# A change to a kernel

A Trainium2 kernel in raw Bass for eight cores. Each change is traced through the code before it is run; then its result is given, and at the end why.

## The inputs

From the reference program:

~~~python
D_MODEL = 1024
BATCH = 16
SEQ = 256
DEPTH = 1
DEC_BATCH = 8
DEC_SEQ = 2048
PAST_LEN = 256
GRID_W = 64
HEAD_DIM = 64
NA_HEADS = 8
NA_ROWS = 8
NA_COLS = 16
SWA_HEADS = 8
SWA_KV_HEADS = 2
SWA_GROUPS = SWA_HEADS // SWA_KV_HEADS
SWA_WINDOW = 128
BLOCK = 128
FFN_DIM = 2816
ROPE_BASE = 10000.0
EPS = 1e-6
NEG_INF = -1e30
N_MOD = 9
NA_WIDTH = NA_HEADS * HEAD_DIM
SWA_Q_WIDTH = SWA_HEADS * HEAD_DIM
SWA_KV_WIDTH = SWA_KV_HEADS * HEAD_DIM
IN_SPLITS = (NA_WIDTH, 2 * NA_WIDTH, 3 * NA_WIDTH,
             3 * NA_WIDTH + SWA_Q_WIDTH,
             3 * NA_WIDTH + SWA_Q_WIDTH + SWA_KV_WIDTH,
             3 * NA_WIDTH + SWA_Q_WIDTH + 2 * SWA_KV_WIDTH)
IN_COLS = IN_SPLITS[-1] + 2 * D_MODEL
def setup_inputs(seed: int = 0) -> dict:
    key = jax.random.key(seed)
    ks = jax.random.split(key, 32)
    nrm = lambda k, shape, s: jax.random.normal(k, shape, jnp.float32) * s
    D, F = D_MODEL, FFN_DIM
    return {
        "x_prompt": nrm(ks[0], (BATCH, SEQ, D), 1.0),
        "x_sample": nrm(ks[1], (DEC_BATCH, DEC_SEQ, D), 1.0),
        "cache_na_k": nrm(ks[2], (DEC_BATCH, DEPTH, PAST_LEN, NA_HEADS, HEAD_DIM), 1.0),
        "cache_na_v": nrm(ks[3], (DEC_BATCH, DEPTH, PAST_LEN, NA_HEADS, HEAD_DIM), 1.0),
        "cache_swa_k": nrm(ks[4], (DEC_BATCH, DEPTH, PAST_LEN, SWA_KV_HEADS, HEAD_DIM), 1.0),
        "cache_swa_v": nrm(ks[5], (DEC_BATCH, DEPTH, PAST_LEN, SWA_KV_HEADS, HEAD_DIM), 1.0),
        "c": nrm(ks[6], (DEC_BATCH, D), 1.0),
        "c_ctx": nrm(ks[7], (D,), 1.0),
        "w_ada": nrm(ks[8], (DEPTH, D, N_MOD * D), 0.5 * D ** -0.5),
        "b_ada": nrm(ks[9], (DEPTH, N_MOD * D), 0.01),
        "norm_ffn1": 1.0 + nrm(ks[10], (DEPTH, D), 0.01),
        "ffn1_w_gate": nrm(ks[11], (DEPTH, D, F), D ** -0.5),
        "ffn1_w_up": nrm(ks[12], (DEPTH, D, F), D ** -0.5),
        "ffn1_w_down": nrm(ks[13], (DEPTH, F, D), F ** -0.5),
        "norm_mix": 1.0 + nrm(ks[14], (DEPTH, D), 0.01),
        "w_in": nrm(ks[15], (DEPTH, D, IN_COLS), D ** -0.5),
        "na_rel_bias": nrm(ks[16], (DEPTH, NA_HEADS, 2 * NA_ROWS - 1, 2 * NA_COLS - 1), 0.1),
        "swa_sink": nrm(ks[17], (DEPTH, SWA_HEADS), 0.5),
        "w_branch_na": nrm(ks[18], (DEPTH, NA_WIDTH, D), NA_WIDTH ** -0.5),
        "w_branch_swa": nrm(ks[19], (DEPTH, SWA_Q_WIDTH, D), SWA_Q_WIDTH ** -0.5),
        "w_out": nrm(ks[20], (DEPTH, D, D), D ** -0.5),
        "norm_ffn2": 1.0 + nrm(ks[21], (DEPTH, D), 0.01),
        "ffn2_w_gate": nrm(ks[22], (DEPTH, D, F), D ** -0.5),
        "ffn2_w_up": nrm(ks[23], (DEPTH, D, F), D ** -0.5),
        "ffn2_w_down": nrm(ks[24], (DEPTH, F, D), F ** -0.5),
        "norm_final": 1.0 + nrm(ks[25], (D,), 0.01),
    }
~~~

## The kernel

This version passes the check below. Parts that the changes do not touch are left out, as marked.

~~~python
import numpy as np
from contextlib import ExitStack
import concourse.bass as bass
import concourse.mybir as mybir
from concourse.bass_utils import run_bass_kernel_spmd
F32 = mybir.dt.float32
BF16 = mybir.dt.bfloat16
AF = mybir.ActivationFunctionType
ALU = mybir.AluOpType
D = 1024
FF = 2816
NCH = 8
NF = 22
T = 2560
TS = 2048
TILE = 512
NT = 5
EPS = 1e-6
NEG = -30000.0
G = 2
NG = NF // G
LOOK = 3
SLOTS = (0, 2, 6)
HOME = (4, 0, 1, 2, 3)
ADDED = [(1, 0), (1, 1), (1, 2)] + [(2, t) for t in range(1, 5)] + [(3, t) for t in range(4)]
COLS = ((0, 24), (9, 31), (25, 31), (41, 23))
SEGS = (("n01", 0, 8, (0, 1), 0), ("n23", 0, 8, (2, 3), 0), ("t01", 0, 8, (0, 1), 1), ("t23", 0, 8, (2, 3), 1),
        ("b01", 0, 8, (0, 1), 2), ("b23", 0, 8, (2, 3), 2), ("above", 8, 4, (0, 1, 2, 3), 0), ("below", -3, 3, (0, 1, 2, 3), 0))
SEG_N = {s[0]: s[2] * sum(COLS[b][1] for b in s[3]) for s in SEGS}
SEG_AT = {}
for _s in SEGS:
    SEG_AT[_s[0]] = sum(SEG_N[n] for n in SEG_AT)
BIAS_N = sum(SEG_N.values()) + 1
class Use:
    def __init__(self, b, need, full, done):
        self.b, self.need, self.full, self.done = b, need, full, done
        self.step = None
class Banks:
    def __init__(self):
        self.freed, self.filled, self.turn = [0] * 8, [0] * 8, {}
    def take(self, b, readers=1):
        u = Use(b, self.freed[b], self.filled[b] + 1, self.freed[b] + readers)
        self.freed[b] += readers
        self.filled[b] += 1
        return u
    def ring(self, name, ids, readers=1):
        i = self.turn.get(name, 0)
        self.turn[name] = i + 1
        return self.take(ids[i % len(ids)], readers)
class Step:
    def __init__(self, br, c, kind, t, n, **more):
        self.br, self.c, self.kind, self.t, self.n = br, c, kind, t, n
        self.m = more.get("m", 0)
        self.g, self.row0, self.seg = more.get("g", 0), more.get("row0", 0), more.get("seg")
        self.parts = more.get("parts", ())
        self.first = self.final = False
        self.no = self.bias_no = self.unit = None
        self.slot, self.prev = 0, None
def steps_of(br, c):
    out = []
    for t in range(4):
        own = [Step(br, c, "ctx", t, TILE, m=m) for m in range(2)]
        if br == 0:
            pre = "t" if t == 0 else "b" if t == 3 else "n"
            for half in ("01", "23"):
                own.append(Step(br, c, "na", t, SEG_N[pre + half], g=t, row0=0, seg=pre + half))
            if t > 0:
                own.append(Step(br, c, "na", t, SEG_N["above"], g=t - 1, row0=0, seg="above"))
            if t < 3:
                own.append(Step(br, c, "na", t, SEG_N["below"], g=t + 1, row0=5, seg="below"))
        else:
            for m, pair in enumerate(((4 * t + 1, 4 * t - 1), (4 * t + 2, 4 * t + 4), (4 * t, 4 * t + 3))):
                parts = [(mb, max(4 * t, mb - 1), min(4 * t + 3, mb + 1)) for mb in pair if 0 <= mb < 16]
                own.append(Step(br, c, "band", t, sum(128 * (n1 - n0 + 1) for _, n0, n1 in parts), parts=parts, m=m))
        own.insert(3, own.pop(1))
        own[0].first = own[-1].final = True
        out += own
    own = [Step(br, c, "pr", 4, TILE, m=m) for m in range(2)]
    own[0].first = own[-1].final = True
    return out + own
def build():
    nc = bass.Bass("TRN2", target_bir_lowering=False)
    def din(name, shape):
        return nc.dram_tensor(name, shape, F32, kind="ExternalInput").ap()
    def dout(name, shape):
        return nc.dram_tensor(name, shape, F32, kind="ExternalOutput").ap()
# ... lines 87 to 110 left out
    scrX = nc.dram_tensor("scrX", [NT, 128, 4096], F32).ap()
    B = Banks()
    u_ada, u_st, u_pj, gu, dn, u_mg, u_wo = {}, {}, {}, {}, {}, {}, {}
    plan = []
    def ada(piece):
        u_ada[piece] = B.take(7)
        plan.append(("ada", piece))
        if piece >= 4 and piece + 3 < 18:
            plan.append(("ld_ada", piece + 3))
    def norm(n, t):
        u_st[n, t] = B.take(7)
        plan.append(("st", n, t))
    def proj(*key):
        readers = 2 if key in stores else 1
        u_pj[key] = B.ring("pj", range(6), readers)
        plan.append(("pj",) + key)
    def down(ph, g, t, dc):
        dn[ph, g, t, dc] = B.ring("dn", (4, 5, 6))
        plan.append(("dn", ph, g, t, dc))
        if t == 4 and dc == 7 and g + 2 < NG:
            plan.append(("ld_d", ph, g + 2))
    def squares(n, t, cs=range(NCH)):
        plan.append(("sq", n, t, cs))
    def scale(n, t, cs=range(NCH)):
        plan.append(("nm", n, t, cs))
    def out_proj(t, sq=None, nm=None):
        for dc in range(NCH):
            u_wo[t, dc] = B.ring("gu", range(4))
            plan.append(("wo", t, dc))
            if nm:
                scale(*nm, range(dc, dc + 1))
            at0 = 0 if sq in ADDED else 2
            if sq and dc in (at0, at0 + 2):
                squares(*sq, range(2 * (dc - at0), 2 * (dc - at0) + 4))
        if sq:
            norm(*sq)
    stores = {}
    for blk in range(16, 20):
        stores["vn", 0, blk] = len(stores)
    for c in range(4):
        stores["kn", c, 4] = len(stores)
    stores["vs", 0, 4] = len(stores)
    stores["ks", 0, 4] = len(stores)
    FIRST = [(g, t) for t in range(NT) for g in range(2)]
    MIDDLE = [(g, t) for g in range(2, NG - 2) for t in range(NT)]
    LAST = ([(9, 0), (9, 1), (10, 0), (9, 2), (10, 1), (9, 3), (10, 2), (9, 4), (10, 3), (10, 4)],
            [(9, 0), (9, 1), (10, 0), (10, 1), (9, 2), (10, 2), (9, 3), (10, 3), (9, 4), (10, 4)])
    SQ = {0: {(0, 1): (0, 2), (1, 1): (0, 3), (1, 2): (0, 4), (10, 1): (1, 0), (10, 2): (1, 1), (10, 3): (1, 2)},
          2: {(1, 0): (2, 2), (1, 1): (2, 3), (1, 2): (2, 4), (9, 2): (3, 0), (9, 3): (3, 1), (9, 4): (3, 2), (10, 4): (3, 3)}}
    NM = {0: {(1, 1): (0, 2), (0, 2): (0, 3, 0), (1, 2): (0, 3, 4), (0, 3): (0, 4, 0), (1, 3): (0, 4, 4), (9, 3): (1, 0, 0), (10, 2): (1, 0, 4), (9, 4): (1, 1, 0),
              (10, 3): (1, 1, 4), (10, 4): (1, 2)},
          2: {(0, 0): (2, 1), (0, 1): (2, 2, 0), (1, 1): (2, 2, 4), (0, 3): (2, 4, 0), (1, 3): (2, 4, 4), (10, 2): (3, 0, 0),
              (9, 3): (3, 0, 4), (10, 3): (3, 1, 0), (9, 4): (3, 1, 4), (10, 4): (3, 2)}}
    fsteps, fno = [], {}
    def feed_forward(ph):
        pend = []
        order = FIRST + MIDDLE + LAST[ph // 2]
        for k, (g, t) in enumerate(order):
            fno[ph, g, t] = len(fsteps)
            fsteps.append((ph, g, t))
            first = ph == 0 and g < 2 and t == 0
            sq, nm = SQ[ph].get((g, t)), NM[ph].get((g, t))
            soon = SQ[ph].get(order[k + 1]) if k + 1 < len(order) else None
            todo = []
            if not first:
                todo = [(*key, dc) for key in pend for dc in range(NCH)]
                pend = []
            if ph == 0 and (g, t) == (0, 1):
                pend = [todo[8][:2]]
                todo = todo[:8]
            if ph == 2 and (g, t) in ((0, 1), (0, 2)):
                out_proj(t + 2, nm=(2, 3) if t == 2 else None)
            for q in range(4):
                j, what = q // 2, ("gate", "up")[q % 2]
                gu[ph, g, t, j, what] = B.ring("gu", range(4))
                plan.append((what, ph, g, t, j))
                if q == 3 and t == 4 and g + 2 < NG:
                    plan.append(("ld_gu", ph, g + 2))
                if ph == 0 and (g, t, q) == (0, 1, 0):
                    for piece in (4, 5):
                        ada(piece)
                if ph == 0 and g > 0 and q == 3 and (t == 1 or (t == 3 and g in (2, 4))):
                    ada(6 + len([1 for p in u_ada if p >= 6]))
                if sq and sq not in ADDED and q < 2:
                    squares(*sq, range(4 * q, 4 * q + 4))
                if sq in ADDED and q == 0:
                    squares(*sq, range(6, 8))
                if soon in ADDED and q > 0:
                    squares(*soon, range(2 * q - 2, 2 * q))
                if sq and q == 3:
                    norm(*sq)
                if (ph, g, t) == (0, 1, 0) and q == 1:
                    norm(0, 1)
                if nm and len(nm) == 3:
                    scale(*nm[:2], range(nm[2] + q, nm[2] + q + 1))
                n = len(todo) // 4
                for i, (g1, t1, dc) in enumerate(todo[n * q:n * q + n]):
                    down(ph, g1, t1, dc)
                    if nm and len(nm) == 2 and i < 2:
                        scale(*nm, range(2 * q + i, 2 * q + i + 1))
                if nm and not todo:
                    scale(*nm, range(2 * q, 2 * q + 2))
                if (ph, g, t) == (0, 1, 0) and q >= 2:
                    scale(0, 1, range(4 * q - 8, 4 * q - 4))
            if (ph, g, t) == (0, 0, 0):
                squares(0, 1)
            pend.append((g, t))
        if ph == 0:
            squares(1, 3)
        for dc in range(NCH):
            down(ph, *pend[0], dc)
    for piece in range(4):
        plan.append(("ld_ada", piece))
    plan += [("ld_gu", 0, 0), ("ld_gu", 0, 1), ("ld_d", 0, 0), ("ld_ada", 4), ("ld_ada", 5), ("ld_d", 0, 1), ("ld_ada", 6)]
    squares(0, 0)
    norm(0, 0)
    for piece in range(4):
        ada(piece)
    scale(0, 0)
    feed_forward(0)
    plan.append(("mixers",))
    for t in range(NT):
        if t == 1:
            squares(1, 4)
        for b in range(4):
            proj("vn", 0, 4 * t + b)
            if t < 2 and b == 1:
                norm(1, 3 + t)
            if t == 0 and b >= 2:
                scale(1, 3, range(4 * b - 8, 4 * b - 4))
            if t == 2 and b < 2:
                scale(1, 4, range(4 * b, 4 * b + 4))
        proj("qn", 0, t)
        proj("kn", 0, t)
    before_att = list(B.freed)
    steps, units, biased, steps_end, ended = [], [], [], {}, []
    slots = {"turn": 0, 0: None, 1: None, 2: None}
    def slot(user):
        i = slots["turn"] % 3
        slots["turn"] += 1
        before, slots[i] = slots[i], user
        return SLOTS[i], before
    def fillers(keys):
        uses = []
        b, before = slot(uses)
        for j, key in enumerate(keys):
            u = B.take(b + j, 2 if key in stores else 1)
            u.step = before if isinstance(before, Step) else None
            u_pj[key] = u
            uses.append(u)
            plan.append(("pj",) + key)
    for br in range(2):
        if br == 1:
            for t in range(NT):
                fillers([("ks", 0, t), ("qs", 0, t)])
        queue = [s for c in range(4) for s in steps_of(br, c)]
        for i in range(len(queue) + LOOK):
            if i < len(queue):
                s = queue[i]
                s.no = len(steps)
                steps.append(s)
                if s.kind in ("na", "band"):
                    s.bias_no = len(biased)
                    biased.append(s)
                if s.first:
                    units.append(s)
                s.unit = len(units) - 1
                s.slot, s.prev = slot(s)
                steps_end[br, s.c] = len(steps)
                plan.append(("S", s))
            if ended:
                plan.append(("div", ended.pop(0)))
            if i >= LOOK:
                s = queue[i - LOOK]
                if s.first:
                    if br == 0:
                        fillers([("qn", s.c + 1, s.t), ("kn", s.c + 1, s.t)] if s.c < 3 else [("vs", 0, s.t)])
                    elif s.c < 3:
                        fillers([("qs", s.c + 1, s.t)])
                plan.append(("PV", s))
                if s.final:
                    ended.append(s)
        plan.append(("div", ended.pop(0)))
    for dc in range(NCH):
        for t in range(NT):
            u_mg[dc, t] = [B.ring("mg", range(4)) for _ in range(4)]
            plan.append(("mg", dc, t))
    plan += [("ld_gu", 2, 0), ("ld_gu", 2, 1), ("ld_d", 2, 0), ("ld_d", 2, 1)]
    out_proj(0)
    out_proj(1, sq=(2, 0))
    out_proj(2, sq=(2, 1), nm=(2, 0))
    feed_forward(2)
    squares(3, 4)
    scale(3, 3)
    norm(3, 4)
    scale(3, 4)
    ropes = [(p[1], p[2], p[3]) for p in plan if p[0] == "pj" and p[1] in ("qs", "ks") and p[3] < 4]
    rope_no = {r: i for i, r in enumerate(ropes)}
    def cs_load(n):
        return n // 2 if n < 8 else n - 4
    with ExitStack() as st:
        def sem(name):
            return st.enter_context(nc.semaphore(name))
        ps_full = [sem(f"ps_full{i}") for i in range(8)]
        ps_free = [sem(f"ps_free{i}") for i in range(8)]
        d_prm, d_band = sem("d_prm"), sem("d_band")
        d_x = [sem(f"d_x{i}") for i in range(NT)]
        d_ada = [sem(f"d_ada{i}") for i in range(4)]
        d_wg = [sem(f"d_wg{i}") for i in range(2)]
        d_wd = [sem(f"d_wd{i}") for i in range(2)]
        d_spill = [sem(f"d_spill{i}") for i in range(NT)]
        d_xt2 = [sem(f"d_xt2_{i}") for i in range(NT)]
        d_wvn, d_wqn, d_wsk, d_wvs = [sem(n) for n in ("d_wvn", "d_wks", "d_wqs", "d_wvs")]
        d_wqk = [sem(f"d_wqk{i}") for i in range(4)]
        d_bias = [sem(f"d_bias{i}") for i in range(2)]
        d_ck, d_cv, d_wo = sem("d_ck"), sem("d_cv"), sem("d_wo")
        d_cs = [sem(f"d_cs{i}") for i in range(2)]
        d_mg = [sem(f"d_mg{i}") for i in range(2)]
        d_kv = [sem(f"d_kv{i}") for i in range(2)]
        d_dup = [sem(f"d_dup{i}") for i in range(NT)]
        d_y = sem("d_y")
        v_set, v_sc, a_sct, a_es = [sem(n) for n in ("v_set", "v_sc", "a_sct", "a_es")]
        d_st = [sem(f"d_st{i}") for i in range(4)]
        sq_full, sq_free, sq_add = sem("sq_full"), sem("sq_free"), sem("sq_add")
        rs_exp, tm_full, h_done, fin_norm = sem("rs_exp"), sem("tm_full"), sem("h_done"), sem("fin_norm")
        s_full, l_full, p_full, p_free = sem("s_full"), sem("l_full"), sem("p_full"), sem("p_free")
        o_full, o_ev, o_ln, o_rec, y_done = [sem(n) for n in ("o_full", "o_ev", "o_ln", "o_rec", "y_done")]
        r_dve, r_mul, r_done = sem("r_dve"), sem("r_mul"), sem("r_done")
        m_done, m_sg = sem("m_done"), sem("m_sg")
        ps = st.enter_context(nc.psum_tensor("ps", [128, 8, 512], F32))
        banks = [ps[:, i, :] for i in range(8)]
        sizes = {F32: 4, BF16: 2}
        BASE = 16512
        at = [BASE]
        def put(name, shape, dt, offset=None):
            size = sizes[dt] * int(np.prod(shape[1:]))
            if offset is None:
                offset = at[0]
                at[0] += -(-size // 32) * 32
            assert offset + size <= 229344, (name, offset + size)
            return nc.alloc_sbuf_tensor_at(name, shape, dt, offset=offset)
        hT = put("hT", [128, NCH, T], BF16)
        W0 = at[0]
        wslot = [put(f"wslot{i}", [128, 6144], BF16) for i in range(2)]
        ones_b = put("ones_b", [128, 128], BF16)
        one64 = put("one64", [128, 64], BF16)
        scal = put("scal", [128, 3, 3, NCH, 2], F32)
        prm = put("prm", [128, 124], F32)
        modT = put("modT", [128, 72, 2], F32)
        scT = put("scT", [128, NCH, 2], BF16)
        es = put("es", [128, 4], F32)
        sqb = put("sqb", [128, NCH, 512], BF16)
        rstd = put("rstd", [128, 3, 512], F32)
        ada3 = put("ada3", [128, 4096], BF16, at[0])
        tmpn = put("tmpn", [128, 4, 512], F32)
        R0 = at[0]
        badaT = prm[:, 0:72]
        gains = prm[:, 72:96].rearrange("p (i c) -> p i c", i=3)
        gfin = prm[:, 96:104]
        sinks = prm[:, 120:124]
        condT = prm[:, 104:120].rearrange("p (k c) -> p c k", k=2)
        xT = put("xT", [128, NT, NCH, TILE], F32, R0)
        actb = [put(f"actb{i}", [128, 2, 512], BF16, R0 + 81920 + 2048 * i) for i in range(3)]
        sgb = [put(f"sgb{i}", [128, 512], F32, R0 + 88064 + 2048 * i) for i in range(2)]
        adas = [put(f"adas{i}", [128, 4096], BF16, R0 + 92160 + 8192 * i) for i in range(3)]
        ssum = put("ssum", [128, 512], F32, R0 + 116736)
        w_vn = put("w_vn", [128, NCH, 512], BF16, R0 + 65536)
        w_qk = [put(f"w_qk{i}", [128, NCH, 256], BF16, (R0 + 73728, W0, W0 + 20480)[i]) for i in range(3)]
        w_qs = put("w_qs", [128, NCH, 512], BF16, W0 + 4096)
        w_ks = put("w_ks", [128, NCH, 128], BF16, W0 + 12288)
        w_vs = put("w_vs", [128, NCH, 128], BF16, W0 + 16384)
        w_g = [put(f"w_g{i}", [128, 3072], BF16, W0 + (18432, 0)[i]) for i in range(2)]
        yT = put("yT", [128, NCH, T], BF16, R0)
        bias = [put(f"bias{i}", [128, 2, BIAS_N], BF16, R0 + (40960, 25600)[i]) for i in range(2)]
        qn = [put(f"qn{i}", [128, T], BF16, R0 + (81920, 56320)[i]) for i in range(2)]
        kn = [put(f"kn{i}", [128, T], BF16, R0 + (87040, 61440)[i]) for i in range(2)]
        osb = put("osb", [128, 2, 2, 512], F32, R0 + 66560)
        kvst = [rstd[:, 2, :], put("kvst", [128, 512], F32, R0 + 74752)[:]]
        vst = [put(f"vst{i}", [128, 512], F32, R0 + (56320, 58368, 20480, 22528)[i]) for i in range(4)]
        band = put("band", [128, 3, TILE], BF16, R0 + 110592)
        ropet = put("ropet", [128, 4, 512], F32, R0 + 102400)
        vn = put("vn", [128, 20, 512], BF16, R0 + 92160)
        cvn = put("cvn", [128, 2, 512], BF16, R0 + 116736)
        ckn = put("ckn", [128, 4, 256], BF16, R0 + 118784)
        cks = put("cks", [128, 2, 256], BF16, R0 + 113664)
        cvs = put("cvs", [128, 2, 128], BF16, R0 + 114688)
        vs = put("vs", [128, 20, 128], BF16, R0 + 40960)
        csT = put("csT", [128, 2, 2, TILE], F32, R0 + 81920)
        ks = put("ks", [128, 2, T], BF16, R0 + 92160)
        qs = [put(f"qs{i}", [128, T], BF16, R0 + (56320, 61440)[i]) for i in range(2)]
        mT = [put(f"mT{t}", [128, NCH, TILE], BF16, R0 + (81920, 40960, 49152, 57344, 108544)[t]) for t in range(NT)]
        wo = put("wo", [128, NCH, D], BF16, R0 + 92160)
        def tsl(t):
            return slice(t * TILE, (t + 1) * TILE)
        def kind(t):
            return 0 if t < 4 else 1
        def ffn_w(slot):
            w = wslot[slot]
            return (w[:, 0:2048].rearrange("p (c n) -> p c n", c=8), w[:, 2048:4096].rearrange("p (c n) -> p c n", c=8),
                    w[:, 4096:6144].rearrange("p (j n) -> p j n", j=G))
        def w_qk_of(c):
            return w_qk[(0, 1, 2, 1)[c]]
        def ada_w(piece):
            return ada3[:] if piece == 3 else adas[(piece - 1) % 3 if piece >= 4 else piece][:]
        def d_ada_of(piece):
            return d_ada[3] if piece == 3 else d_ada[(piece - 1) % 3 if piece >= 4 else piece]
        def adds(n, t):
            return 7 * (ADDED.index((n, t)) + 1)
        def products(i):
            return len([n for n in range(i) if divmod(n, NT) not in ADDED])
        ADA_LOADS = {p: 16 if p <= 3 else 16 * ((p - 4) // 3 + 2) for p in range(18)}
        def ffn_loads(ph, g):
            return 16 * (g // 2 + 1 + (0 if ph == 0 else (NG + 1 - g % 2) // 2))
        def grid(ap):
            return ap.rearrange("p (r c) -> p r c", c=64)
        def rects(s):
            out, off = [], 0
            _, _, nr, bs, _ = [g for g in SEGS if g[0] == s.seg][0]
            for b in bs:
                c0, ncol = COLS[b]
                out.append((b, off, nr * ncol, slice(s.row0, s.row0 + nr), slice(c0, c0 + ncol)))
                off += nr * ncol
            return out
        def s_banks(s):
            return ps[:, s.slot:s.slot + 2, 0:s.n]
        def p_tile(s):
            return sqb[:, 2 * (s.no % 4):2 * (s.no % 4) + 2, 0:s.n]
        def l_tile(s):
            return tmpn[:, 2 * (s.bias_no % 2):2 * (s.bias_no % 2) + 2, 0:s.n]
        def values(s, hh, blk):
            at0 = 128 * s.c + 64 * hh if s.br == 0 else 64 * (s.c // 2)
            if s.kind == "ctx":
                return (cvn if s.br == 0 else cvs)[:, s.m, at0:at0 + 64]
            return (vn if s.br == 0 else vs)[:, blk, at0:at0 + 64]
        def pair_keys(s, at0, n):
            if s.br == 0:
                return [kn[s.c % 2][:, at0:at0 + n]] * 2
            return [ks[:, (s.c // 2 + hh) % 2, at0:at0 + n] for hh in range(2)]
        def pe(e):
            def step_read(s):
                if s.kind in ("na", "band"):
                    e.wait_ge(l_full, s.bias_no + 1)
                else:
                    e.wait_ge(p_full, s.no + 1)
            def fill(u, pairs):
                if u.step:
                    step_read(u.step)
                if u.need:
                    e.wait_ge(ps_free[u.b], u.need)
                n = len(pairs)
                for i, (out, lhs, rhs) in enumerate(pairs):
                    mm = e.matmul(out, lhs, rhs, start=(i == 0), stop=(i == n - 1))
                mm.then_inc(ps_full[u.b], 1)
            for p in plan:
# ... lines 465 to 526 left out
                elif what == "pj":
# ... lines 528 to 539 left out
                    elif name in ("qn", "kn"):
# ... lines 541 to 543 left out
                        fill(u, [(banks[u.b], w_qk_of(i)[:, k, at0:at0 + 128], hT[:, k, tsl(t)]) for k in range(NCH)])
                    elif name in ("qs", "ks"):
                        if t == 0 and i == 0:
                            e.wait_ge(d_wqn if name == "ks" else d_wsk, 16)
                        wv = w_qs if name == "qs" else w_ks
                        fill(u, [(banks[u.b], wv[:, k, i * 128:(i + 1) * 128], hT[:, k, tsl(t)]) for k in range(NCH)])
                    else:
# ... lines 551 to 561 left out
                elif what == "S":
# ... lines 563 to 573 left out
                    if s.first:
                        if s.br == 0:
                            for name, t in (("qn", s.t), ("kn", min(s.t + 1, 3) if s.t < 4 else 4)):
                                u = u_pj[name, s.c, t]
                                e.wait_ge(ps_free[u.b], u.done)
                        else:
                            if s.t < 4:
                                e.wait_ge(r_done, rope_no["qs", s.c, s.t] + 1)
                                e.wait_ge(r_done, rope_no["ks", 0, min(s.t + 1, 3)] + 1)
                            else:
                                for u in (u_pj["qs", s.c, 4], u_pj["ks", 0, 4]):
                                    e.wait_ge(ps_free[u.b], u.done)
                            if s.c == 0:
                                for t in (0, 1) if s.t == 0 else (min(s.t + 1, 3),) if s.t < 4 else (4,):
                                    e.wait_ge(d_dup[t], 32)
                    q = (qn if s.br == 0 else qs)[s.c % 2]
                    todo = []
                    if s.kind == "ctx":
                        kk = ckn[:, s.c, s.m * 128:(s.m + 1) * 128] if s.br == 0 else cks[:, s.c // 2, s.m * 128:(s.m + 1) * 128]
                        todo.append((0, TILE, [kk, kk], q[:, tsl(s.t)]))
                    elif s.kind == "pr":
# ... lines 595 to 613 left out
                elif what == "PV":
                    s = p[1]
                    if s.first:
# ... lines 617 to 620 left out
                        else:
                            e.wait_ge(o_ev, s.unit)
                        if s.br == 0 and s.c == 0:
                            u = u_pj["vn", 0, min(4 * s.t + 7, 15) if s.t < 4 else 19]
                            v = u_pj["vn", 0, min(4 * s.t + 6, 14) if s.t < 4 else 18]
                            e.wait_ge(ps_free[u.b], u.done)
                            e.wait_ge(ps_free[v.b], v.done)
                        if s.br == 1 and s.c == 0 and s.t == 0:
                            u = u_pj["vs", 0, 4]
                            e.wait_ge(ps_free[u.b], u.done)
# ... lines 631 to 679 left out
        def act(e):
# ... lines 681 to 698 left out
            for p in plan:
# ... lines 700 to 776 left out
                elif what == "div":
# ... lines 778 to 784 left out
                    e.wait_ge(o_ev, n + 1)
                    add = 0.0 if s.br == 0 else es[:, s.c:s.c + 1]
                    e.activation(rstd[:, n % 2, :], osb[:, n % 2, 1, :], AF.Ln, bias=add, scale=1.0).then_inc(o_ln, 1)
                    e.wait_ge(o_ln, n + 1)
# ... lines 789 to 798 left out
        def dve(e):
            def shift_scale(ph, piece):
                u = u_ada[piece]
                e.wait_ge(ps_free[u.b], u.done)
                e.scalar_tensor_tensor(scal[:, ph, 0, :, :], modT[:, (3 * ph + 1) * 8:(3 * ph + 2) * 8, :], 1.0,
                                       gains[:, ph, :].unsqueeze(2).to_broadcast([128, 8, 2]), ALU.add, ALU.mult)
                e.tensor_copy(scal[:, ph, 1, :, :], modT[:, 3 * ph * 8:(3 * ph + 1) * 8, :]).then_inc(v_sc, 1)
            def gate(ph, piece):
                u = u_ada[piece]
                e.wait_ge(ps_free[u.b], u.done)
                e.tensor_scalar(scal[:, ph, 2, :, :], modT[:, (3 * ph + 2) * 8:(3 * ph + 3) * 8, :],
                                0.5 if ph != 1 else 1.0, None, ALU.mult).then_inc(v_sc, 1)
# ... lines 811 to 813 left out
            for p in plan:
# ... lines 815 to 875 left out
                elif what == "pj":
# ... lines 877 to 901 left out
                    else:
                        dst = qs[i % 2][:, tsl(t)] if name == "qs" else ks[:, i, tsl(t)]
                        if (name, i, t) == ("ks", 0, 0):
                            e.wait_ge(o_full, steps[steps_end[0, 3] - 1].unit + 1)
                        if name == "qs" and i >= 2 and t == 0:
                            e.wait_ge(o_full, steps[steps_end[1, i - 2] - 1].unit + 1)
                        if t == 4:
# ... lines 909 to 918 left out
                                        ).then_inc(ps_free[u.b], 1)
                elif what == "S" and p[1].kind in ("na", "band"):
                    s = p[1]
                    k = s.bias_no
                    if s.kind == "band":
                        if s.c == 0 and s.t == 0:
                            e.wait_ge(d_band, 16)
                        table = band[:, s.m, 0:s.n].unsqueeze(1).to_broadcast([128, 2, s.n])
                    else:
                        if s.seg == "t01":
                            e.wait_ge(d_bias[s.c % 2], 16 * (s.c // 2 + 1))
                        table = bias[s.c % 2][:, :, SEG_AT[s.seg]:SEG_AT[s.seg] + s.n]
                    e.wait_ge(s_full, s.no + 1)
                    if k >= 2:
                        e.wait_ge(p_full, biased[k - 2].no + 1)
                    e.scalar_tensor_tensor(l_tile(s), s_banks(s), 0.125, table, ALU.mult, ALU.add).then_inc(l_full, 1)
                elif what == "PV" and p[1].final:
                    s = p[1]
                    n = s.unit
                    if n == 0:
                        e.wait_ge(d_spill[4], 16)
                    if n >= 2:
                        e.wait_ge(y_done, n - 1)
                    e.wait_ge(o_full, n + 1)
                    e.tensor_copy(osb[:, n % 2], ps[:, 4:6, :]).then_inc(o_ev, 1)
                elif what == "mg":
                    dc, t = p[1:]
                    n = dc * NT + t
                    bg1, bg2, bb1, bb2 = u_mg[dc, t]
                    if n == 0:
                        e.wait_ge(y_done, len(units))
                        for i in range(2):
                            e.wait_ge(d_kv[i], 16 * ((len(stores) - 3 - i) // 2))
                    for ug, ub, i in ((bg1, bb1, 0), (bg2, bb2, 2)):
                        e.wait_ge(ps_free[ug.b], ug.done)
                        e.wait_ge(ps_full[ub.b], ub.full)
                        e.tensor_tensor(tmpn[:, i + n % 2, :], banks[ub.b], tmpn[:, i + n % 2, :], ALU.mult
                                        ).then_inc(ps_free[ub.b], 1)
                    e.wait_ge(ps_free[bb1.b], bb1.done)
                    e.wait_ge(ps_free[bb2.b], bb2.done)
                    e.tensor_tensor(mT[t][:, dc, :], tmpn[:, n % 2, :], tmpn[:, 2 + n % 2, :], ALU.add).then_inc(m_done, 1)
                elif what == "wo":
                    t, dc = p[1:]
                    if dc == 0:
                        e.wait_ge(d_xt2[t], 16)
                    u = u_wo[t, dc]
                    e.wait_ge(ps_full[u.b], u.full)
                    e.scalar_tensor_tensor(xT[:, HOME[t], dc, :], banks[u.b], scal[:, 1, 2, dc, kind(t):kind(t) + 1],
                                           xT[:, HOME[t], dc, :], ALU.mult, ALU.add).then_inc(ps_free[u.b], 1)
        def pool(e):
            def ada_load(piece):
                if piece >= 4:
                    u = u_ada[piece - 4 if piece <= 6 else piece - 3]
                    e.wait_ge(ps_full[u.b], u.full)
                e.dma_start(out=ada_w(piece), in_=w_ada[piece]).then_inc(d_ada_of(piece), 16)
            def ffn_load(part, ph, g):
                if g >= 2:
                    u = gu[ph, g - 2, 4, 1, "up"] if part == "ld_gu" else dn[ph, g - 2, 4, 7]
                    e.wait_ge(ps_full[u.b], u.full)
                elif ph == 2:
                    u = u_mg[7, 4][3]
                    e.wait_ge(ps_full[u.b], u.full)
                cols, d = (slice(0, 4096), d_wg) if part == "ld_gu" else (slice(4096, 6144), d_wd)
                e.dma_start(out=wslot[g % 2][:, cols], in_=(f1w if ph == 0 else f2w)[g][:, cols]).then_inc(d[g % 2], 16)
            def qk_load(c):
                e.dma_start(out=w_qk_of(c)[:].rearrange("p k n -> p (k n)"), in_=wqk_na[c]).then_inc(d_wqk[c], 16)
            def bias_load(c):
                e.dma_start(out=bias[c % 2][:].rearrange("p h n -> p (h n)"), in_=bias_in[c]).then_inc(d_bias[c % 2], 16)
            def mg_load(dc):
                if dc >= 2:
                    u = u_mg[dc - 2, 4][3]
                    e.wait_ge(ps_full[u.b], u.full)
                e.dma_start(out=w_g[dc % 2][:], in_=w_mg[dc]).then_inc(d_mg[dc % 2], 16)
            def mixer_loads():
                u = u_ada[17]
                e.wait_ge(ps_full[u.b], u.full)
                e.wait_ge(sq_add, adds(1, 2))
                e.dma_start(out=ckn[:].rearrange("p c n -> p (c n)"), in_=ck_na).then_inc(d_ck, 16)
                e.dma_start(out=cvn[:].rearrange("p m n -> p (m n)"), in_=cv_na).then_inc(d_cv, 16)
                e.wait_ge(tm_full, (NT + 1) * NCH)
                e.wait_ge(d_spill[0], 16)
                e.dma_start(out=w_vn[:].rearrange("p k n -> p (k n)"), in_=wv_na).then_inc(d_wvn, 16)
                qk_load(0)
                u = dn[0, 10, 4, 7]
                e.wait_ge(ps_full[u.b], u.full)
                qk_load(1)
                e.wait_ge(tm_full, 2 * NT * NCH)
                for t in range(1, NT):
                    e.wait_ge(d_spill[t], 16)
                bias_load(0)
                e.dma_start(out=cks[:].rearrange("p c n -> p (c n)"), in_=ck_sw).then_inc(d_ck, 16)
                e.dma_start(out=cvs[:].rearrange("p m n -> p (m n)"), in_=cv_sw).then_inc(d_cv, 16)
                bias_load(1)
                qk_load(2)
            for p in plan:
                what = p[0]
                if what == "ld_ada":
                    ada_load(p[1])
                elif what in ("ld_gu", "ld_d"):
                    ffn_load(*p)
                elif what == "mixers":
                    mixer_loads()
                elif what == "sq" and p[1:3] in ADDED:
                    n, t, cs = p[1:]
                    for c in cs:
                        if c == 0:
                            continue
                        e.wait_ge(sq_full, (n * NT + t) * NCH + c + 1)
                        i = adds(n, t) - 7 + c
                        if i > 1:
                            e.wait_ge(sq_add, i - 1)
                        e.tensor_tensor(ssum[:] if c < 7 else sqb[:, 7, :], sqb[:, 0, :] if c == 1 else ssum[:], sqb[:, c, :],
                                        ALU.add).then_inc(sq_add, 1)
                elif what == "div":
                    s = p[1]
                    n = s.unit
                    e.wait_ge(o_rec, n + 1)
                    e.wait_ge(o_ev, n + 1)
                    dst, o, r = yT[:, 4 * s.br + s.c, tsl(s.t)], osb[:, n % 2, 0, :], rstd[:, n % 2, :]
                    if s.br == 0 and s.t < 4:
                        dst = dst.rearrange("p (r c b) -> p r b c", r=8, b=4)
                        o, r = [a.rearrange("p (r b c) -> p r b c", r=8, b=4) for a in (o, r)]
                    e.tensor_tensor(dst, o, r, ALU.mult).then_inc(y_done, 1)
                    if s.br == 0 and s.t == 4:
                        if s.c == 0:
                            qk_load(3)
                            e.dma_start(out=w_qs[:].rearrange("p k n -> p (k n)"), in_=wq_sw).then_inc(d_wsk, 16)
                            e.dma_start(out=w_ks[:].rearrange("p k n -> p (k n)"), in_=wk_sw).then_inc(d_wqn, 16)
                            e.dma_start(out=w_vs[:].rearrange("p k n -> p (k n)"), in_=wv_sw).then_inc(d_wvs, 16)
                        if s.c < 2:
                            bias_load(s.c + 2)
                        if s.c == 1:
                            mg_load(0)
                        if s.c == 3:
                            e.dma_start(out=band[:].rearrange("p m n -> p (m n)"), in_=c_band).then_inc(d_band, 16)
                    if s.br == 1 and s.t == 4 and s.c == 2:
                        mg_load(1)
                    if s.br == 1 and s.t == 4 and s.c == 3:
                        e.dma_start(out=wo[:].rearrange("p k n -> p (k n)"), in_=w_out).then_inc(d_wo, 16)
                elif what == "pj" and p[1] in ("qs", "ks") and p[3] < 4:
                    name, i, t = key = p[1:]
                    u, n = u_pj[key], rope_no[key]
                    dst = qs[i % 2][:, tsl(t)] if name == "qs" else ks[:, i, tsl(t)]
                    e.wait_ge(r_dve, n + 1)
                    e.tensor_tensor(ropet[:, 2 * (n % 2), :], ropet[:, 2 * (n % 2), :], csT[:, cs_load(n) % 2, 1, :], ALU.mult
                                    ).then_inc(r_mul, 1)
                    e.wait_ge(ps_free[u.b], u.done)
                    e.wait_ge(r_mul, n + 1)
                    e.tensor_tensor(dst, ropet[:, 2 * (n % 2), :], ropet[:, 2 * (n % 2) + 1, :], ALU.add).then_inc(r_done, 1)
                elif what == "mg" and p[2] == 4 and p[1] < 6:
                    mg_load(p[1] + 2)
        def sp(e):
            e.dma_start(out=prm[:], in_=prm_in).then_inc(d_prm, 16)
            def x_load(t):
                e.dma_start(out=xT[:, HOME[t]].rearrange("p c n -> p (c n)"), in_=x_fm[t]).then_inc(d_x[t], 16)
            x_load(0)
            e.wait_ge(d_ada[3], 16)
            x_load(1)
            e.wait_ge(d_wg[1], 16)
            x_load(2)
            e.wait_ge(d_ada[1], 32)
            x_load(3)
            x_load(4)
            for t in range(NT):
                u = dn[0, NG - 1, t, 7]
                e.wait_ge(ps_free[u.b], u.done)
                e.dma_start(out=scrX[t], in_=xT[:, HOME[t]].rearrange("p c n -> p (c n)")).then_inc(d_spill[t], 16)
            def store(key):
                u, n = u_pj[key], stores[key]
                e.wait_ge(ps_free[u.b], u.done)
                if key[0] == "vn":
                    e.dma_start(out=nv_na[n], in_=vst[n][:]).then_inc(d_st[n], 16)
                    return
                if key[0] == "kn":
                    dst, src = nk_na[key[1]], kvst[n % 2]
                elif key[0] == "vs":
                    dst = nv_sw.rearrange("(b p) n -> p b n", p=128)
                    src = kvst[n % 2].rearrange("p (b n) -> p b n", n=128)
                else:
                    dst, src = nk_sw, kvst[n % 2]
                e.dma_start(out=dst, in_=src).then_inc(d_kv[n % 2], 16)
            def load_cs(load):
                e.dma_start(out=csT[:, load % 2].rearrange("p j n -> p (j n)"), in_=c_cs[load % 4]).then_inc(d_cs[load % 2], 16)
            for blk in range(16, 20):
                store(("vn", 0, blk))
            for c in range(4):
                store(("kn", c, 4))
                if c == 3:
                    e.wait_ge(o_full, steps[steps_end[0, 2] - 1].unit + 1)
                    load_cs(0)
                    load_cs(1)
            def change_over(t):
                for lo, hi in ((0, 64), (64, 0)):
                    e.dma_start(out=ks[hi:hi + 64, 1, tsl(t)], in_=ks[lo:lo + 64, 0, tsl(t)]).then_inc(d_dup[t], 16)
            store(("vs", 0, 4))
            for n in range(len(ropes)):
                if n == 8:
                    store(("ks", 0, 4))
                    change_over(4)
                if ropes[n][0] == "ks":
                    e.wait_ge(r_done, n + 1)
                    change_over(ropes[n][2])
                load = cs_load(n) + 2
                if (n == len(ropes) - 1 or cs_load(n + 1) != cs_load(n)) and load < 16:
                    e.wait_ge(r_done, n + 1)
                    load_cs(load)
            for t in range(NT):
                if t == 0:
                    e.wait_ge(y_done, len(units))
                    e.wait_ge(d_kv[1], 16 * ((len(stores) - 4) // 2))
                else:
                    u = u_mg[7, 4][3] if t < 3 else u_wo[1 if t == 3 else 3, 7]
                    e.wait_ge(ps_full[u.b], u.full)
                e.dma_start(out=xT[:, HOME[t]].rearrange("p c n -> p (c n)"), in_=scrX[t]).then_inc(d_xt2[t], 16)
            for t in range(NT):
                k = 4 if t < 4 else 2
                for c in range(0, NCH, k):
                    e.wait_ge(fin_norm, 8 * t + c + k)
                    e.dma_start(out=y_fm[t, :, c * TILE:(c + k) * TILE],
                                in_=xT[:, HOME[t], c:c + k].rearrange("p c n -> p (c n)")).then_inc(d_y, 16)
            e.wait_ge(d_y, 16 * (2 * NT + 2))
            for d in d_st:
                e.wait_ge(d, 16)
            for i in range(2):
                e.wait_ge(d_kv[i], 16 * ((len(stores) - 3 - i) // 2))
        with nc.Block() as block:
            @block.tensor
            def _(e):
                pe(e)
            @block.scalar
            def _(e):
                act(e)
            @block.vector
            def _(e):
                dve(e)
            @block.gpsimd
            def _(e):
                pool(e)
            @block.sync
            def _(e):
                sp(e)
    return nc
ORDER = np.arange(TILE).reshape(8, 4, 16).transpose(0, 2, 1).reshape(-1)
def _consts():
    tok = np.arange(TS)
    row = (tok // 64).astype(np.float32)
    col = (tok % 64).astype(np.float32)
    freqs = np.power(np.float32(10000.0), -np.arange(16, dtype=np.float32) / np.float32(16)).astype(np.float32)
    cos = np.zeros((128, TS), np.float32)
    sin = np.zeros((128, TS), np.float32)
    for p in range(128):
        d = p % 64
        pos = row if d < 32 else col
        dd = d % 32
        ang = (pos * freqs[dd % 16]).astype(np.float32)
        cos[p] = np.cos(ang)
        sin[p] = np.sin(ang) * (-1.0 if dd < 16 else 1.0)
    tok = ORDER[:128]
    kj, qi = tok[:, None], tok[None, :]
    free, low, high = np.zeros((128, 128)), np.where(kj <= qi, 0.0, NEG), np.where(kj >= qi, 0.0, NEG)
    band = np.concatenate([low, free, high, high, low, free, high, low, free, high, low, free], axis=1).astype(np.float32)
    at = (np.arange(4)[:, None] * TILE + ORDER[None, :]).reshape(-1)
    cos, sin = cos[:, at], sin[:, at]
    cs = np.stack([cos.reshape(128, 4, TILE), sin.reshape(128, 4, TILE)], axis=2).transpose(1, 0, 2, 3)
    return dict(c_cs=np.ascontiguousarray(cs.reshape(4, 128, 1024)),
                c_band=np.ascontiguousarray(band))
def _bias_index():
    ri, ci = np.arange(128) // 16, np.arange(128) % 16
    dr, dc, ok = [], [], []
    for _, rho0, nr, bs, edge in SEGS:
        for b in bs:
            c0, ncol = COLS[b]
            rho = np.repeat(np.arange(rho0, rho0 + nr), ncol)[None, :]
            qc = np.tile(np.arange(c0, c0 + ncol), nr)[None, :]
# ... lines 1193 to 1204 left out
_NC_CACHE = {}
def kernel(**inputs):
    return _run(_prep(**inputs))
# ... lines 1208 to 1214 left out
    def ffn_blocks(wg, wu, wd):
        gate = f(wg)[0].reshape(8, 128, NG, 256).transpose(2, 1, 0, 3).reshape(NG, 128, 2048)
        up = f(wu)[0].reshape(8, 128, NG, 256).transpose(2, 1, 0, 3).reshape(NG, 128, 2048)
        down = f(wd)[0].reshape(NG, 2, 128, D).transpose(0, 2, 1, 3).reshape(NG, 128, 2048)
        return tight(np.concatenate([gate, up, down], axis=2))
    def rows(w, k=8):
        return w.reshape(k, 128, -1).transpose(1, 0, 2)
# ... lines 1222 to 1263 left out
def _run(in_maps):
# ... lines 1265 to 1267 left out
    R = res.results
# ... lines 1269 to 1278 left out
    def gather(name):
        out = np.stack([own[name][i // 2][(i % 2) * 256:(i % 2 + 1) * 256] for i in range(16)], axis=0)
        return np.ascontiguousarray(out[:, None].astype(np.float32))
# ... lines 1282 to 1284 left out
~~~

## The check

Each version is built for the chip and then run in the instruction-level simulator with its race detector on. The run must end, and the outputs must be finite and agree with the reference within bounds. A version can fail by a data race, a semaphore race, a deadlock, NaN or inf, wrong values, a read of memory that it has not written, or a refusal by the build. The simulator fills memory that was never written with NaN and refuses most reads of bytes that still belong to an earlier tile.

## Change 1, to the kernel above

~~~diff
--- before.py
+++ after.py
@@ -262,7 +262,8 @@
     for br in range(2):
         if br == 1:
             for t in range(NT):
-                fillers([("ks", 0, t), ("qs", 0, t)])
+                fillers([("ks", 0, t), ("qs", 0, t)] if t < 3 else [("ks", 0, t)])
+            ahead = [("qs", c, t) for c in range(4) for t in range(NT)][3:]
         queue = [s for c in range(4) for s in steps_of(br, c)]
         for i in range(len(queue) + LOOK):
             if i < len(queue):
@@ -285,8 +286,8 @@
                 if s.first:
                     if br == 0:
                         fillers([("qn", s.c + 1, s.t), ("kn", s.c + 1, s.t)] if s.c < 3 else [("vs", 0, s.t)])
-                    elif s.c < 3:
-                        fillers([("qs", s.c + 1, s.t)])
+                    elif ahead:
+                        fillers([ahead.pop(0)])
                 plan.append(("PV", s))
                 if s.final:
                     ended.append(s)
@@ -1051,7 +1052,7 @@
                             mg_load(0)
                         if s.c == 3:
                             e.dma_start(out=band[:].rearrange("p m n -> p (m n)"), in_=c_band).then_inc(d_band, 16)
-                    if s.br == 1 and s.t == 4 and s.c == 2:
+                    if s.br == 1 and s.t == 1 and s.c == 3:
                         mg_load(1)
                     if s.br == 1 and s.t == 4 and s.c == 3:
                         e.dma_start(out=wo[:].rearrange("p k n -> p (k n)"), in_=w_out).then_inc(d_wo, 16)
~~~

### Trace

1. The hunks in order.
- Prologue of branch 1: `fillers` takes a `ks`,`qs` pair for t<3 and `ks` alone for t=3,4. This touches PSUM slots (0,2,6), `ropes` order and `qs`.
- `ahead`: the `(qs,c,t)` list from its fourth entry, 17 entries.
- Branch 1 filler: one entry is popped at each unit's first PV, replacing `qs` of c+1.
- Pool: `mg_load(1)` moves from the div of (c=2,t=4) to the div of (c=3,t=1). This touches `w_g[1]` and `d_mg[1]`.

2. Is each `qs` projected before its S? Unit j (0..19) pops linear entry j+3. At the first PV of unit j, S has reached only three steps past its first step. Units have 5,5,5,5,2 steps, so unit j+3 begins at least 12 steps on. Unit 0 pops (0,3), unit 7 pops (2,0), unit 16 pops (3,4); units 17 to 19 find the list empty. Every projection precedes its S on the PE.

3. Does the rope numbering still match the cos/sin loads? `ropes` keeps t<4. New order: ks0,qs0,ks1,qs1,ks2,qs2,ks3, then qs(0,3) as n=7, then qs(1,0) as n=8. (0,4) is filtered out. `cs_load` gives 0,0,1,1,2,2,3,3,4; load 3 is tile 3 for n=6 and n=7, load 4 is tile 0 for n=8. The last is n=19, load 15, tile 3. The list is identical to the earlier one, so the tables agree.

4. Can SP stall the PE now that n=7 is late? SP waits `r_done` 8 before load 5, then at n==8 stores `ks` 4 and runs `change_over(4)`. Units 0, 1 and 2 need `d_dup` 0/1, 2 and 3, issued at n=0,2,4,6. Unit 4 needs `d_dup[4]`, hence `r_done` 8, whose projection is at unit 0's PV, long before step 20. Load 3, needed by n=7, is issued after `r_done` 4. No cycle.

5. Can a one-bank filler expose the slot's second bank? Call the prologue's first slot x. t=3 takes only the low bank of x, t=4 only that of x+1; the high banks last held qs(0,0) and qs(0,1). Step 0 takes x+2. Step 1 takes x with `prev` = [ks3], but step 0 has `r_done` ≥ 3, and the pool raises it only after `ps_free` of rope 1, so qs(0,0) was read.

6. Step 2 takes x+1 with `prev` = [ks4]; qs(0,1) is rope 3, beyond `r_done` 3. How S waits on a list `prev` is in left-out lines; the list carries the `ks` 4 use, whose evacuation includes the DVE's `if t == 4` path. That DVE work is queued after rope 3, and the Trainium skill gives VectorE a strict FIFO. Step 0's `prev`, [ks2,qs2], also includes rope 5 on the DVE. The reader of qs(0,1) precedes both, so the bank is released.

7. Later single fillers: at i=3 the filler takes x, whose earlier user is Step 1. `u.step` makes `fill` call `step_read`, which covers both banks of that step. The following Step finds the filler in the low bank and a high bank already read. The high bank is already read on the middle trips too.

8. Are `qs` rows overwritten early? `qs[i % 2]` for (2,0) is written from unit 7, and the DVE waits `o_full` of branch 1's unit 4. Unit 4's PVs precede that filler on the PE, so the wait is satisfiable; tiles t=1..4 follow it on the DVE, and the pool writes after `r_dve`. The rows being replaced belong to c=0, all consumed.

9. Unit 4's S waits `ps_free` for qs(0,4) and ks(0,4). qs(0,4) is popped at unit 1, and banks count monotonically through `need`. The delayed `store(("ks", 0, 4))` reads `kvst[1]`, which has no later writer among the stores.

10. `mg_load(1)`: `w_g[1]` occupies W0..W0+6144 and overlaps `w_qs` from W0+4096, so k=0,1. The last reader is qs(3,4), placed before unit 16's first PV. The div of unit 16 waits `o_ev`, which follows `o_full` of unit 16, which follows that projection on the in-order PE. Unit 16 is c=3,t=1, exactly the new condition, met once. `w_qk[1]` was last read in branch 0. `d_mg[1]` still gets its first 16 before the `mg` phase.

11. `wo` covers `ks` and most of `ropet`. The last rope, qs(3,3), comes from unit 15; S of unit 18 waits its `r_done`, and unit 19's div follows. Ordered.

12. Forecast: a pass. The riskiest access is Step 2's write to the high bank of qs(0,1), closed by the DVE's order before the `ks` 4 release; the weight overwrite is closed by `e.wait_ge(o_ev, n + 1)`. The remaining doubt lies in the left-out S and DVE lines.

Verdict before the run: it passes the check (chance of passing: 88 in 100).

### Result

The version passed the check. It also gave the right result on a Trainium2 chip.

## Why change 1 passed

A near version failed with a data race:

~~~text
RaceCondition: Single-core race (core 0)
WRITE(w_g1_75) without proper synchronization with prior op READ(w_qs_71) which is PE instruction #5970, but this WRITE is only synchronized with PE instructions through #5969. The current op is SDMA packets on SWDGE queue 0 (qPoolDynamic) engines 0,1,2,3,4,5,6,7,8,9,10,11,12,13,14,15 (#58 on engine 0).
Prior Instruction I-7595 :  PE Matmult out=[dt.float32@ps_set+3072:[[4096, 128], [1, 512]]] in=[dt.bfloat16@hT_43_set+1536:[[20480, 128], [1, 512]], dt.bfloat16@w_qs_71_set+384:[[4096, 128], [1, 128]]] start_tensor_calc=True stop_tensor_calc=False tile_size=(128, 128) tile_position=(0, 0) 
[cut]
~~~

From that version to this one:

~~~diff
--- before.py
+++ after.py
@@ -1053,5 +1053,5 @@
                         if s.c == 3:
                             e.dma_start(out=band[:].rearrange("p m n -> p (m n)"), in_=c_band).then_inc(d_band, 16)
-                    if s.br == 1 and s.t == 4 and s.c == 2:
+                    if s.br == 1 and s.t == 1 and s.c == 3:
                         mg_load(1)
                     if s.br == 1 and s.t == 4 and s.c == 3:
~~~

The easiest break is reuse of weight space. `w_g[1]` spans 6144 bytes from `W0`; `w_qs` starts at `W0 + 4096`, so `mg_load(1)` overwrites its k=0 and k=1 rows. With `ahead`, unit j of branch 1 pops entry j+3, so qs(3,4), the last reader of `w_qs`, is projected at unit 16, which is c=3, t=1. The new condition `s.t == 1 and s.c == 3` issues the load after that unit's `e.wait_ge(o_ev, n + 1)`; its final PVs follow the projection on the PE, and the Trainium skill says matmuls finish in program order.

The near version kept `s.t == 4 and s.c == 2`, unit 14, with qs(3,3) and qs(3,4) still to come at units 15 and 16. Its message fits: the write is `w_g1`; the read has `w_qs` offset 384 (k=0, i=3) and `hT` offset 1536 (k=0, t=3), the first matmul of qs(3,3), which the load's waits do not cover. In the kernel before the change that condition was safe, because qs(3,4) was projected at unit 14 itself. The deciding rule, from the code and the message: a load over weights needs a wait behind their last reader.

The trace in hindsight. The forecast was right. Step 10 decided it: unit 16, the k=0 and k=1 overlap and the `o_ev` chain recount correctly, and the near version's message confirms this risk. Step 12 ranked the high bank of qs(0,1) first and the weight overwrite second; the near run shows the second as the sharper danger. Step 6 rested on the left-out S wait and DVE evacuation code; the simulator pass settles that doubt for the checker, and the chip run gave the right result. Step 2's 12-step margin, step 3's identical rope list and step 4's `r_done` counts also recount correctly.

To carry over. When projections are spread later in a schedule, find the last read of their weights in the new order, and check that every load overlapping those bytes is issued behind a wait that follows that read.
